# A change to a kernel

A Trainium2 kernel in Tile for eight cores. Each change is traced through the code before it is run; then its result is given, and at the end why.

## The inputs

From the reference program:

~~~python
D_MODEL = 1024
BATCH = 1
SEQ = 512
DEPTH = 1
HEAD_DIM = 64
ATTN_WIDTH = D_MODEL // 2
N_ATTN_HEADS = ATTN_WIDTH // HEAD_DIM
N_KV_HEADS = 2
KV_WIDTH = N_KV_HEADS * HEAD_DIM
WINDOW = 128
BLOCK = 128
ROPE_THETA = 500000.0
ROTARY_DIM = HEAD_DIM // 4
POOL_WINDOWS = (2, 4, 8, 16)
N_POOL_GROUPS = len(POOL_WINDOWS)
POOL_WIDTH = D_MODEL // 2
POOL_GROUP_WIDTH = POOL_WIDTH // N_POOL_GROUPS
MIX_WIDTH = ATTN_WIDTH + POOL_WIDTH
IN_WIDTH = ATTN_WIDTH + 2 * KV_WIDTH + POOL_WIDTH
D_FF = 2816
EPS = 1e-6
kernel_name = 'hybrid_window_gqa_multiscale_pool_macaron'
_drawn_inputs = setup_float32
def setup_float32(seed: int = 0) -> dict:
    key = jax.random.key(0)
    ks = jax.random.split(key, 18)
    f32 = jnp.float32
    L = DEPTH
    def nrm(k, shape, scale):
        return jax.random.normal(k, shape, f32) * scale
    def gain(k, shape, s=0.05):
        return 1.0 + s * jax.random.normal(k, shape, f32)
    return {
        'x': nrm(ks[0], (BATCH, SEQ, D_MODEL), 1.0),
        'ffn1_norm': gain(ks[1], (L, D_MODEL)),
        'ffn1_w_gate': nrm(ks[2], (L, D_MODEL, D_FF), D_MODEL ** -0.5),
        'ffn1_w_up': nrm(ks[3], (L, D_MODEL, D_FF), D_MODEL ** -0.5),
        'ffn1_w_down': nrm(ks[4], (L, D_FF, D_MODEL), D_FF ** -0.5),
        'mix_norm': gain(ks[5], (L, D_MODEL)),
        'w_in': nrm(ks[6], (L, D_MODEL, IN_WIDTH), D_MODEL ** -0.5),
        'sink_logits': nrm(ks[7], (L, N_ATTN_HEADS), 0.5),
        'pool_w': nrm(ks[8], (L, N_POOL_GROUPS, POOL_GROUP_WIDTH, POOL_GROUP_WIDTH), POOL_GROUP_WIDTH ** -0.5),
        'pool_scale': gain(ks[9], (L, POOL_WIDTH), 0.1),
        'w_out': nrm(ks[10], (L, MIX_WIDTH, D_MODEL), MIX_WIDTH ** -0.5),
        'ffn2_norm': gain(ks[11], (L, D_MODEL)),
        'ffn2_w_gate': nrm(ks[12], (L, D_MODEL, D_FF), D_MODEL ** -0.5),
        'ffn2_w_up': nrm(ks[13], (L, D_MODEL, D_FF), D_MODEL ** -0.5),
        'ffn2_w_down': nrm(ks[14], (L, D_FF, D_MODEL), D_FF ** -0.5),
        'final_norm': gain(ks[15], (D_MODEL,)),
    }
def setup_float32(seed=0):
    import zlib
    import numpy as np
    out = dict(_drawn_inputs(seed))
    spreads = {}
    factors = {'sink_logits': 64.0, 'ffn2_norm': 3.277}
    for name, (base, spread) in spreads.items():
        noise = np.random.default_rng([zlib.crc32(name.encode()), seed]).standard_normal(out[name].shape)
        drawn = base * np.exp(spread * noise) if base else spread * noise
        out[name] = jnp.asarray(drawn.astype(out[name].dtype))
    for name, factor in factors.items():
        out[name] = (out[name] * factor).astype(out[name].dtype)
    return out
def setup_inputs():
    return {k: jnp.asarray(v).astype(jnp.bfloat16) for k, v in setup_float32(0).items()}
~~~

## The kernel

This version passes the check below. Parts that the changes do not touch are left out, as marked.

~~~python
import ml_dtypes
import numpy as np
import concourse.bass as bass
from concourse import mybir
from concourse.masks import make_identity
from concourse.replica_groups import get_cc_xor_peer_info
BF = mybir.dt.bfloat16
F32 = mybir.dt.float32
ACT = mybir.ActivationFunctionType
ALU = mybir.AluOpType
AX = mybir.AxisListType
GROUPS = [list(range(8))]
S, D, FS, EPS = 512, 1024, 352, 1e-6
KT = D // 128
MS = (0, 2, 1)
Y1C = [(0, 4), (4, 2), (6, 2)]
X2C = [(0,), (4, 5, 6, 7), (1, 2, 3)]
WINS = (2, 4, 8, 16)
def input_shard_spec():
    t = ("core_a", "core_b", "hbm")
    spec = {}
    for f in ("ffn1", "ffn2"):
        spec[f + "_w_gate"] = (None, None, t)
        spec[f + "_w_up"] = (None, None, t)
        spec[f + "_w_down"] = (None, t, None)
    return spec
def _tables():
    pos = np.arange(S, dtype=np.float64)
    inv = 500000.0 ** (-np.arange(0, 16, 2, dtype=np.float64) / 16)
    ang = pos[:, None] * inv[None, :]
    cos = np.ones((64, S))
    sin = np.zeros((64, S))
    for i in range(16):
        cos[i] = np.cos(ang[:, i % 8])
        sin[i] = np.sin(ang[:, i % 8])
    cos = np.concatenate([cos, cos], 0)
    sin = np.concatenate([sin, sin], 0)
    rope = np.stack([cos, sin, cos / 8, sin / 8], 1)
    rope = rope.reshape(128, 4, 8, 64).transpose(2, 0, 1, 3).astype(np.float32)
    perm = np.zeros((128, 128), np.float32)
    for b in (0, 64):
        for i in range(8):
            perm[b + i + 8, b + i] = -1.0
            perm[b + i, b + i + 8] = 1.0
    mask = np.zeros((8, 128, 320), np.float32)
    band = np.zeros((8, 64, 4, 64), np.float32)
    halo = np.zeros((8, 8, 8, 2, 4, 64), np.float32)
    for r in range(8):
        q = r * 64 + np.arange(128) % 64
        k = (r - 2) * 64 + np.arange(320)
        ok = (np.abs(q[:, None] - k[None, :]) <= 128) & (k >= 0)[None, :] & (k < S)[None, :]
        mask[r] = np.where(ok, 0.0, -1e30)
        for gi, w in enumerate(WINS):
            h = w // 2
            for t in range(64):
                tg = r * 64 + t
                row = np.zeros(S)
                for lo, hi in ((tg - h, tg + h - 1), (tg - h + 1, tg + h)):
                    a, b = max(lo, 0), min(hi + 1, S)
                    row[a:b] += 0.5 / (b - a)
                row[tg] -= 1.0
                band[r, :, gi, t] = row[r * 64:r * 64 + 64]
                if r > 0:
                    halo[r, r - 1, :, 1, gi, t] = row[r * 64 - 8:r * 64]
                if r < 7:
                    halo[r, r + 1, :, 0, gi, t] = row[r * 64 + 64:r * 64 + 72]
    band = band.reshape(8, 64, 2, 2, 64).transpose(0, 2, 1, 3, 4).reshape(8, 128, 2, 64)
    halo = halo.reshape(8, 64, 2, 2, 2, 64).transpose(0, 3, 1, 2, 4, 5).reshape(8, 128, 2, 2, 64)
    b16 = ml_dtypes.bfloat16
    p = np.arange(128)
    half = 0.5 * (p[:, None] % 16 == np.arange(32)[None, :])
    quad = (p[:, None] % 32 == p[None, :] % 32).astype(np.float32)
    return rope, perm.astype(b16), mask.astype(b16), band.astype(b16), halo.astype(b16), half.astype(b16), quad
def kernel(tc, ins, outs):
    nc = tc.nc
    out = outs[0]
    rope_d, perm_d, mask_d, band_d, halo_d, half_d, quad_d = (nc.inline_tensor(a, name=n) for a, n in zip(_tables(), ("t_rope", "t_perm", "t_mask", "t_band", "t_halo", "t_half", "t_quad")))
    ET = mybir.EngineType
    with tc.sbuf_pool(name="sb", bufs=1) as sb, tc.psum_pool(name="ps", bufs=1) as ps:
        def T(shape, dt, name, tag=None):
            return sb.tile(shape, dt, name=name, tag=tag or name)
        def B(i, shape, name, dt=F32):
            return ps.tile(shape, dt, name=name, tag=f"b{i}")
        x_tok = T([128, 4, D], BF, "x_tok")
        ident = T([128, 128], BF, "ident")
        grow_a = T([8, 128], BF, "grow_a")
        grow_b = T([16, 128], BF, "grow_b")
        wg = {f: T([128, KT, 384], BF, f + "g", "wg") for f in ("ffn1",)}
        wu = {f: T([128, KT, FS], BF, f + "u", "wu") for f in ("ffn1",)}
        wd = {f: T([128, 3, D], BF, f + "d") for f in ("ffn1", "ffn2")}
        x_own = T([64, D], BF, "x_own")
        w_in = T([128, KT, 1280], BF, "w_in")
        w_out = T([128, KT, D], BF, "w_out")
        rope = T([128, 4, 64], F32, "rope")
        mask1 = T([128, 320], BF, "mask1")
        mask = T([128, 4, 321], BF, "mask")
        band = T([128, 2, 64], BF, "band")
        halo = T([128, 2, 2, 64], BF, "halo")
        perm = T([128, 128], BF, "perm")
        sink = T([1, 8], BF, "sink")
        pool_w = T([128, 4, 128], BF, "pool_w")
        pool_s = T([128, 512], BF, "pool_s")
        ones = T([128, 128], BF, "ones")
        eps_t = T([128, 1], F32, "eps_t")
        half = T([128, 32], BF, "half")
        quad = T([128, 128], F32, "quad")
        gq = T([128, 256], BF, "gq")
        gf1 = T([128, KT], F32, "gf1")
        gfb = T([128, 16], F32, "gfb")
        kT_all = T([128, 12, 64], BF, "kT_all")
        V2 = T([128, 12, 128], BF, "V2")
        Vw = T([128, 3, 128], BF, "Vw")
        pc_h = [[T([128, 256], BF, f"pc_h{b}{e}") for e in range(2)] for b in range(2)]
        one_f = T([1, 1], F32, "one_f")
        sel = T([8, 4], BF, "sel")
        rz = T([128, 4, 128], BF, "rz")
        qbd = T([128, 4, 128], BF, "qbd")
        y1_dst = [T([128, 4, n * 128], BF, f"y1d{c}") for c, (_, n) in enumerate(Y1C)]
        x2_dst = [T([128, 8, len(c), 64], BF, f"x2d{i}") for i, c in enumerate(X2C)]
        r2_dst = T([128, 8, 64], F32, "r2_dst")
        y2_dst = [T([128, D], BF, f"y2d{c}") for c in range(4)]
        o_dst = [T([128, D], BF, f"o_dst{c}") for c in range(4)]
        shared = [t[:] for t in (*y1_dst, *x2_dst, r2_dst, *y2_dst, kT_all, V2, *pc_h[0], *pc_h[1], *o_dst)]
        warm = T([128, 512], BF, "warm")
        def load(dst, src, after=None):
            d = nc.sync.dma_start(out=dst, in_=src)
            if after is not None:
                tc.add_manual_dep(d.ins, after.ins.name, mybir.DependencyInfo(mybir.DependencyClass.Sync, mybir.DependencyReason.DATA), reason="keeps the DMA queues free for the exchange")
            return d
        def wview(n):
            return ins[n][0].rearrange("(k p) f -> p k f", p=128)
        def load_gu(f, k0, k1, after=None):
            load(wg[f][:, k0:k1, 0:FS], wview(f + "_w_gate")[:, k0:k1], after)
            load(wu[f][:, k0:k1], wview(f + "_w_up")[:, k0:k1], after)
        def load_d(f, after=None):
            d_v = ins[f + "_w_down"][0]
            load(wd[f][:, 0:2], d_v[0:256].rearrange("(k p) d -> p k d", p=128), after)
            load(wd[f][0:64, 2], d_v[256:320], after)
            load(wd[f][96:128, 2], d_v[320:352], after)
        def pack_u(f, k0, k1):
            nc.gpsimd.tensor_copy(wg[f][:, k0:k1, FS:384], wu[f][:, k0:k1, 320:FS])
        def rstd(ps_ap, out_ap, tmp_ap):
            nc.scalar.activation(tmp_ap, ps_ap, ACT.Ln, bias=eps_t[0:ps_ap.shape[0]], scale=1.0 / D)
            return nc.scalar.activation(out_ap, tmp_ap, ACT.Exp, scale=-0.5)
        def mm(o, l, r, start=False, stop=False):
            return nc.tensor.matmul(o, lhsT=l, rhs=r, start=start, stop=stop)
        nc.vector.memset(warm[:], 0.0)
        nc.vector.memset(ones[:], 1.0)
        nc.vector.memset(eps_t[:], EPS)
        nc.vector.memset(one_f[:], 1.0)
        make_identity(nc, ident[:])
        for t in (kT_all, V2):
            nc.gpsimd.memset(t[:, 0:2], 0.0)
            nc.gpsimd.memset(t[:, 10:12], 0.0)
        nc.gpsimd.memset(V2[64:128, 9:10], 0.0)
        for i, t in enumerate(o_dst):
            (nc.vector if i < 2 else nc.gpsimd).memset(t[:].bitcast(F32), 0.0)
        with tc.collective(replica_groups=GROUPS, shared_outs=shared, sems=24) as cc, tc.manual_schedule(engines={ET.PE, ET.Activation, ET.DVE, ET.Pool, ET.SP}):
            nsem = iter(cc.sems)
            def mo(o, l, r, start=False, stop=False):
                return nc.tensor.matmul(o, lhsT=l, rhs=r, start=start, stop=stop, skip_group_check=True)
            def exchange(dst, src, tile=None, **kw):
                s = next(nsem)
                inc = cc.remote_dma_broadcast_einops(dst, src, remote_sem=s, **kw)
                cc.wait_inc(s, inc, acquire=[dst if tile is None else tile[:]])
                return cc.last_trigger
            def heat(bank, n, name):
                w = B(bank, [128, 512], name)
                for i in range(n):
                    mm(w[:], warm[:, 0:128], warm[:], True, True)
# ... lines 171 to 182 left out
            load(w_in[:, :, 512:768], wi_v[:, :, 512:768])
            for i, n in enumerate(("mix_norm", "ffn2_norm")):
                load(grow_b[8 * i:8 * i + 8], ins[n][0].rearrange("(k p) -> k p", p=128))
            load(sink[:], ins["sink_logits"][:, :])
            load(half[:], half_d[:, :])
            pid_sp = nc.sync.partition_id()
            load(x_own[:], ins["x"][0, bass.ds(pid_sp * 64, 64), :])
# ... lines 190 to 194 left out
            load(rope[:], rope_d[bass.ds(pid_sp, 1)].rearrange("o p a t -> p (o a) t"))
            load(perm[:], perm_d[:, :])
            load(band[:], band_d[bass.ds(pid_sp, 1)].rearrange("o p g t -> p (o g) t"))
            load(halo[:], halo_d[bass.ds(pid_sp, 1)].rearrange("o p e g t -> p (o e) g t"))
            load(pool_w[:], ins["pool_w"][0].rearrange("g c d -> c g d"))
            load(pool_s[:], ins["pool_scale"][0].unsqueeze(0).to_broadcast([128, 512]))
            load(w_out[:, 4], wview("w_out")[:, 4])
            hT = T([128, 3, S], BF, "hT")
            for a in (rz[:].rearrange("p t c -> p (t c)"), Vw[64:128, 2], hT[64:96, 2]):
                nc.vector.memset(a.bitcast(F32), 0.0)
            P = [T([128, 384], BF, f"P{j}") for j in range(4)]
# ... lines 206 to 209 left out
            def trans(t):
# ... lines 211 to 218 left out
                nc.scalar.activation(junk[:], x_tok[:, t], ACT.Square, accum_out=ss[:, t:t + 1])
            def gu_mm(f, i, k, rhs, cols=slice(0, S), start=False, stop=False):
                w, o = ((wg, 0), (wg, 128), (wg, 256), (wu, 0), (wu, 128))[i]
                mm(accs[i][:, cols], w[f][:, k, o:o + 128], rhs(0, S), start=start, stop=stop)
            def half_mm(f, h, k, rhs, start, stop):
                nc.tensor.matmul(uB[64 * h:64 * h + 64], lhsT=wu[f][:, k, 256:320], rhs=rhs, start=start, stop=stop, tile_position=(0, 64 * h))
            def gu_tile(t):
                tk = slice(t * 128, t * 128 + 128)
                for k in range(2):
                    for i in (0, 1, 3, 4, 2):
                        gu_mm("ffn1", i, k, lambda lo, hi: xT[:, k, t * 128 + lo // 4:t * 128 + hi // 4], tk, t == 0 and k == 0)
# ... lines 230 to 256 left out
            def xk1(k):
                return lambda lo, hi: xT[:, k, lo:hi]
            def gu_k(f, k, xk, start=False):
                for i in range(5):
                    gu_mm(f, i, k, xk(k), start=start)
            def finish(f, i, ks, xk):
                for k in ks:
                    if i < 5:
                        gu_mm(f, i, k, xk(k), stop=k == ks[-1])
                    else:
                        for h in range(2):
                            half_mm(f, h, k, xk(k)(256 * h, 256 * h + 256), k == ks[0], k == ks[-1])
# ... lines 269 to 279 left out
            def silu2(rb):
                gs = T([128, S], F32, "gs2")
                nc.vector.tensor_mul(gs[0:96], accs[2][0:96], rb[0:96])
                sx = T([128, 256], BF, "sgX")
                sy = T([128, S], BF, "sgY")
                for h in range(2):
                    nc.scalar.activation(sx[64 * h:64 * h + 64], gs[0:64, 256 * h:256 * h + 256], ACT.Silu)
                nc.scalar.activation(sy[96:128], gs[64:96], ACT.Silu)
                return sx, sy
            def silu(m, rb):
                gs = T([128, S], F32, f"gs{m}")
                nc.vector.tensor_mul(gs[:], accs[m][:], rb)
                sg = T([128, S], BF, f"sg{m}")
                nc.scalar.activation(sg[:], gs[:], ACT.Silu)
                return sg
            def up_mul(m, sg):
                nc.vector.tensor_mul(hT[:, m], accs[3 + m][:], sg[:])
# ... lines 297 to 307 left out
            s2 = silu2(rb1[:])
            finish("ffn1", 0, K1, xk1)
            sg0 = silu(0, rb1[:])
            gpb = B(7, [128, 16], "gpb", BF)
            nc.tensor.transpose(gpb[:], grow_b[:], ident[0:16, 0:16])
            nc.scalar.copy(gfb[:], gpb[:])
            skp = B(6, [128, 8], "skp")
            mm(skp[:], ones[0:1, :], sink[:], True, True)
# ... lines 316 to 319 left out
            def diagonal(row):
                nc.gpsimd.tensor_mul(diag[:].rearrange("p (i c) -> p i c", c=4), row.rearrange("p (i c) -> p i c", c=4), ident[:].unsqueeze(2).to_broadcast([128, 128, 4]))
            def columns(name):
                col = T([128, 4], F32, name)
                nc.vector.tensor_reduce(col[:], diag[:].rearrange("p (i c) -> p c i", c=4), axis=AX.X, op=ALU.add)
                return col
# ... lines 326 to 338 left out
            def down_mm(f, o, c, ds, ms):
                for m in ms:
                    mm(o[:], hT[:, m, c::4], wd[f][:, m, ds], start=m == 0, stop=m == 1)
            def evac(dst, src, col, on_act):
                if on_act:
                    return nc.scalar.activation(dst, src, ACT.Copy, scale=col)
                return nc.vector.tensor_scalar(dst, src, col, None, ALU.mult)
# ... lines 346 to 358 left out
            op = [B(6, [128, 4, 64], "opA"), B(7, [128, 4, 64], "opB")]
            for e in range(KT):
                mo(op[e // 4][:, e % 4], x_own[:, e * 128:(e + 1) * 128], ident[0:64, 0:64], start=e % 4 == 0)
            load(w_out[:, 5], wview("w_out")[:, 5], gate["y10"])
            for k in (6, 7):
                load(w_out[:, k], wview("w_out")[:, k], gate[2])
            def load_wo(j, e, after):
                load(w_out[64 * e:64 * e + 64, j:j + 2], ins["w_out"][0, 256 * e + 64 * j:256 * e + 64 * j + 128].rearrange("(j h) d -> h j d", h=64), after)
            load_wo(0, 0, gate[2])
            load_wo(0, 1, gate[2])
            load_wo(2, 0, gate[2])
            nc.gpsimd.tensor_mul(pool_w[:], pool_w[:], pool_s[:].rearrange("p (g d) -> p g d", g=4))
            xg = T([128, KT, 64], BF, "xg")
            sq = T([128, KT, 64], BF, "sq")
            kp = B(4, [128, 64], "kp")
# ... lines 374 to 377 left out
            def h1_sum(c):
                d0, nd = Y1C[c]
                ds = slice(d0, d0 + nd)
                a = op[d0 // 4][:, d0 % 4:d0 % 4 + nd]
                for d in range(nd):
                    for t in range(4):
                        mo(op[d0 // 4][:, d0 % 4 + d, t::4], y1_dst[c][:, t, 128 * d:128 * d + 128], half[:, 0:16], stop=d == nd - 1 and t == 3)
                nc.vector.tensor_mul(xg[:, ds], a, gfb[:, ds].unsqueeze(2).to_broadcast([128, nd, 64]))
                nc.scalar.activation(sq[:, ds], a, ACT.Square)
            def k_mm(c):
                for k in range(Y1C[c][0], sum(Y1C[c])):
                    mm(kp[:], w_in[:, k, 512:640], xg[:, k], start=k == 0, stop=k == KT - 1)
            def st_mm(c):
                for k in range(Y1C[c][0], sum(Y1C[c])):
                    mm(stp[:], ones[:], sq[:, k], start=k == 0, stop=k == KT - 1)
            def p_mm(ks):
                for k in ks:
                    for b in range(2):
                        nc.tensor.matmul(pp[64 * b:64 * b + 64], lhsT=xg[:, k], rhs=w_in[:, k, 768 + 256 * b:1024 + 256 * b], start=k == 0, stop=k == KT - 1, tile_position=(0, 64 * b))
            def q_mm(ks):
                for k in ks:
                    for j in range(4):
                        mm(qp[:, j], w_in[:, k, j * 128:(j + 1) * 128], xg[:, k], start=k == 0 and j == 0, stop=k == KT - 1 and j == 3)
            h1_sum(0)
            h1_sum(1)
            k_mm(0)
            q_mm(range(3))
            h1_sum(2)
            st_mm(0)
            k_mm(1)
            st_mm(1)
            q_mm((3,))
            k_mm(2)
            q_mm((4, 5))
            st_mm(2)
            q_mm((6, 7))
            rb = T([128, 64], F32, "rb")
            lb = T([128, 64], F32, "lb")
            rstd(stp[:], rb[:], lb[:])
            kcs = T([128, 2, 64], BF, "kcs")
            k_src = T([128, 64], BF, "k_src")
            qcs = T([128, 2, 4, 64], BF, "qcs")
            nc.vector.tensor_mul(kcs[:], kp[:].unsqueeze(1).to_broadcast([128, 2, 64]), rope[:, 0:2])
            kr = B(1, [128, 64], "kr")
            mm(kr[:], ident[:], kcs[:, 0], start=True)
            mm(kr[:], perm[:], kcs[:, 1], stop=True)
            p_mm(range(3))
            rcp = B(2, [128, 1], "rcp")
            for b in range(2):
                nc.tensor.matmul(rcp[64 * b:64 * b + 64], lhsT=rb[0:1, :], rhs=one_f[:], start=True, stop=True, tile_position=(0, 64 * b))
            p_mm(range(3, 5))
            rc = T([128, 1], F32, "rc")
            nc.vector.tensor_mul(qcs[:, 0], qp[:], rope[:, 2].unsqueeze(1).to_broadcast([128, 4, 64]))
            nc.vector.tensor_mul(k_src[:], kr[:], rb[:])
            nc.vector.tensor_mul(qcs[:, 1], qp[:], rope[:, 3].unsqueeze(1).to_broadcast([128, 4, 64]))
            nc.vector.tensor_copy(rc[:], rcp[:])
            gate["k"] = exchange(kT_all[:, 2:10], k_src[:], repeat="R p t -> S p R t")
            JO = (0, 2, 1, 3)
            sp = [None] * 4
            def masked(j):
                sp[j] = B((2, 4, 5, 0)[j], [128, 321], f"sp{j}")
                mm(sp[j][:], ident[:], mask[:, j], start=True)
            def score(j):
                mm(sp[j][:, 0:320].rearrange("p (a b) -> p a b", a=5), qbd[:, j], kT_all[:, bass.ds(pid_pe, 5)], stop=True)
            qr = [B(i, [128, 2, 64], f"qr{h}") for h, i in enumerate((4, 1))]
            for h in range(2):
                hs = slice(64 * h, 64 * h + 64)
# ... lines 445 to 448 left out
                for o in range(2):
                    hs = slice(64 * o, 64 * o + 64)
                    nc.vector.tensor_mul(qbd[hs, h::2, hs], qr[h][hs], rb[hs].unsqueeze(1).to_broadcast([64, 2, 64]))
            for k in range(KT):
                for b in range(2):
                    nc.tensor.matmul(vp[64 * b:64 * b + 64], lhsT=xg[:, k], rhs=w_in[:, k, 640 + 64 * b:704 + 64 * b], start=k == 0, stop=k == KT - 1, tile_position=(0, 64 * b))
            masked(0)
            p_mm(range(5, 8))
            v_src = T([128, 64], BF, "v_src")
            nc.scalar.activation(v_src[:], vp[:], ACT.Copy, scale=rc[:])
            pc_src = T([128, 256], BF, "pc_src")
            gate["pc"] = nc.scalar.activation(pc_src[:], pp[:], ACT.Copy, scale=rc[:])
            v_sends = [(V2[lo:lo + 64, sl].rearrange("p r (e f) -> p r e f", e=2), v_src[:].rearrange_multi_partition("(e t) f -> e t f", e=2)) for lo, sl in ((0, slice(2, 10)), (64, slice(1, 9)))]
            gate["v"] = exchange(*v_sends[0], tile=V2, repeat="R e t f -> S t R e f")
            for b in range(2):
                for e in range(2):
                    p0 = 64 * b + 56 * e
                    gate["pch"] = exchange(pc_h[b][e][64 * b:64 * b + 64].rearrange_multi_partition("(r p) f -> r p f", p=8), pc_src[p0:p0 + 8], tile=pc_h[b][e], repeat="R p f -> S R p f")
            exchange(*v_sends[1], tile=V2, repeat="R e t f -> S t R e f")
            nc.gpsimd.tensor_copy(Vw[:, 0:2], V2[:, bass.ds(pid_pool, 4)].rearrange("p (c o) f -> p c o f", o=2)[:, :, 0])
            nc.gpsimd.tensor_copy(Vw[0:64, 2], V2[0:64, bass.ds(pid_pool + 4, 1)].rearrange("p o f -> p (o f)"))
            for j in JO:
                if j != 0:
                    masked(j)
                score(j)
            nm = [T([128, 1], F32, f"nm{j}") for j in range(4)]
            dn = [T([128, 1], F32, f"dn{j}") for j in range(4)]
            PT = [T([128, 3, 128], BF, f"PT{j}") for j in range(4)]
            def smax(j):
                nc.vector.tensor_reduce(nm[j][:], sp[j][:], axis=AX.X, op=ALU.max, negate=True)
                nc.scalar.activation(P[j][:, 0:321], sp[j][:], ACT.Exp, bias=nm[j][:], accum_out=dn[j][:])
            def recip(j):
                nc.vector.reciprocal(dn[j][:], dn[j][:])
            def norm(j):
                nc.vector.tensor_scalar(P[j][:, 0:320], P[j][:, 0:320], dn[j][:], None, ALU.mult)
            pt = {}
            def ptrans(j):
                pt[j] = B((2, 4, 5, 0)[j], [128, 3, 128], f"pt{j}", BF)
                for c in range(3):
                    nc.tensor.transpose(pt[j][:, c], P[j][:, c * 128:c * 128 + 128], ident[:])
                if j == 1:
                    nc.vector.tensor_copy(PT[j][:], pt[j][:])
                else:
                    nc.scalar.copy(PT[j][:], pt[j][:])
# ... lines 493 to 496 left out
            def pv(j):
                g = j % 2
                if j < 2:
                    ap[g] = B((1, 3)[g], [128, 2, 128], f"ap{g}")
                for c in range(3):
                    mm(ap[g][:, j // 2], Vw[:, c], PT[j][:, c], start=c == 0 and j < 2, stop=c == 2 and j >= 2)
            def av(g):
                nc.vector.tensor_copy(aT[0:64, g::2], ap[g][0:64, :, 0:64])
                nc.scalar.copy(aT[64:128, g::2], ap[g][64:128, :, 64:128])
            def proj(k, ds):
                r = pT[:, k - 4] if k >= 4 else aT[:, k]
                for d in ds:
                    mo(op[d // 4][:, d % 4], w_out[:, k, d * 128:(d + 1) * 128], r, stop=k == 3)
            wg["ffn2"] = T([128, KT, 384], BF, "ffn2g", "wg")
            wu["ffn2"] = T([128, KT, FS], BF, "ffn2u", "wu")
            load_wo(2, 1, gate["v"])
            for k in (0, 4, 6, 2):
                load_gu("ffn2", k, k + 2, gate["v"])
            smax(0)
            smax(2)
            smax(1)
            dps = [B(i, [128, 2, 64], f"dps{b}") for b, i in enumerate((1, 3))]
            for b in range(2):
                bs = slice(64 * b, 64 * b + 64)
                for i in range(2):
                    mm(dps[b][:, i], pc_src[bs, 128 * i:128 * i + 128], band[bs, i], start=i == 0)
            for b in range(2):
                bs = slice(64 * b, 64 * b + 64)
                for i in range(2):
                    for e in range(2):
                        mm(dps[b][:, i], pc_h[b][e][bs, 128 * i:128 * i + 128], halo[bs, e, i], stop=i == 1 and e == 1)
            for b in range(2):
                nc.vector.tensor_copy(dT[:, 2 * b:2 * b + 2], dps[b][:])
            heat(2, 2, "heat2")
            recip(0)
            smax(3)
            yps = B(1, [128, 4, 64], "yps")
            for g in range(4):
                mm(yps[:, g], pool_w[:, g], dT[:, g], start=g == 0, stop=g == 3)
            nc.vector.tensor_copy(pT[:], yps[:])
            heat(5, 1, "heat3")
            norm(0)
            recip(2)
            norm(2)
            recip(1)
            proj(4, range(8))
            ptrans(0)
            norm(1)
            recip(3)
            norm(3)
            proj(5, range(8))
            ptrans(2)
            ptrans(1)
            proj(6, range(8))
            ptrans(3)
            pv(0)
            pv(2)
            av(0)
            proj(7, range(8))
            pv(1)
            pv(3)
            av(1)
            for k in (0, 2, 1):
                proj(k, range(8))
            proj(3, (0,))
            for k in (0, 4):
# ... lines 563 to 565 left out
            def g2(d0, nd):
                return gfb[:, 8 + d0:8 + d0 + nd].unsqueeze(2).to_broadcast([128, nd, 64])
            def x2x(i):
                gate["x2"] = exchange(x2_dst[i][:], x2s[i][:], repeat="R p a t -> S p R a t")
# ... lines 570 to 581 left out
            def xk2(k):
                return lambda lo, hi: x2_dst[x2k[k][0]][:, lo // 64:hi // 64, x2k[k][1]]
# ... lines 584 to 618 left out
            F = [B(i, [128, 256], f"F{c}") for c, i in enumerate((6, 7))]
            def f_mm(c, i, l, r, **kw):
                nc.tensor.matmul(F[c][32 * i:32 * i + 32, kw.pop("cols", slice(0, 256))], lhsT=l, rhs=r, tile_position=(0, 32 * i), **kw)
            def f_h2(c):
                for w in (h2hi, h2lo):
                    for e in range(2):
                        for q in range(4):
                            f_mm(c, q, w[:, 2 * q + e, c::4], ident[:], cols=slice(128 * e, 128 * e + 128), start=w is h2hi and e == 0, stop=False)
# ... lines 627 to 634 left out
            finish("ffn2", 4, K2, xk2)
            up_mul(1, sg1)
            nc.scalar.preload_act_table_set("natural_log_exp_and_others")
            y2s = [T([128, D], BF, f"y2s{c}") for c in range(4)]
            osr = [T([128, 256], BF, f"osr{c}") for c in range(4)]
            fg = [T([128, 256], F32, f"fg{c}") for c in range(4)]
            H = (slice(0, 512), slice(512, D))
            def zevac(c, z, ds, on_act):
                evac(y2s[c][:, ds], z[:], rc2[:, c:c + 1], on_act)
            def a2a(c):
                exchange(y2_dst[c][:], y2s[c][:], rearrange="R (S t) f -> S (R t) f")
            def f_y(c):
                for q in range(4):
                    f_mm(c, q, half[:], y2_dst[c][:, 256 * q:256 * q + 256], start=False, stop=True)
                sq3 = T([128, 256], BF, f"sq3{c}")
                ss3 = T([128, 1], F32, f"ss3{c}")
                nc.scalar.activation(sq3[:], F[c][:], ACT.Square, accum_out=ss3[:])
                nc.vector.tensor_mul(fg[c][:], F[c][:], gq[:])
                return ss3
            def f_out(c, ss3, bank):
                st3 = B(bank, [128, 1], f"st3{c}")
                mm(st3[:], quad[:], ss3[:], True, True)
                rc3 = T([128, 1], F32, f"rc3{c}")
                lc3 = T([128, 1], F32, f"lc3{c}")
                rstd(st3[:], rc3[:], lc3[:])
                nc.vector.tensor_scalar(osr[c][:], fg[c][:], rc3[:], None, ALU.mult)
# ... lines 661 to 675 left out
            z30 = B(0, [128, 512], "z30")
            down_mm("ffn2", z30, 3, H[0], MS)
            zevac(3, z30, H[0], True)
            F += [B(3, [128, 256], "F2"), B(5, [128, 256], "F3")]
            f_out(0, ss3[0], 4)
            z31 = [B(i, [128, 256], f"z31{i}") for i in (2, 1)]
            for i in range(2):
                ds = slice(512 + 256 * i, 768 + 256 * i)
                down_mm("ffn2", z31[i], 3, ds, MS)
                zevac(3, z31[i], ds, i == 0)
            a2a(3)
            f_h2(2)
            f_h2(3)
            ss3[1] = f_y(1)
# ... lines 690 to 695 left out
            for arm in tc.SwitchCoreId([ET.Pool]):
# ... lines 697 to 705 left out
                if rank == 0:
                    inc = sum(get_cc_xor_peer_info(arm.logical + r, r, node_id_4=arm.node_id_4).peer_dma_mask.bit_count() for r in range(8))
                    for c in range(4):
                        cc.wait_inc(got[c], inc, acquire=[o_dst[c][:]])
        with tc.If(pid_sp == 0):
            for c in range(4):
                nc.sync.dma_start(out=out[0].rearrange("(i c) d -> c i d", c=4)[c], in_=o_dst[c][:])
~~~

## The check

Each version is built for the chip and then run in the instruction-level simulator with its race detector on. The run must end, and the outputs must be finite and agree with the reference within bounds. A version can fail by a data race, a semaphore race, a deadlock, NaN or inf, wrong values, a read of memory that it has not written, or a refusal by the build. The simulator fills memory that was never written with NaN and refuses most reads of bytes that still belong to an earlier tile. Tile gives a tile its slot at its first write; tiles of one tag take their slots in the order in which the code first writes them, while other ready work may be reordered; a deadlock over slots is found when the kernel is built.

## Change 1, to the kernel above

~~~diff
--- before.py
+++ after.py
@@ -35,8 +35,8 @@
         sin[i] = np.sin(ang[:, i % 8])
     cos = np.concatenate([cos, cos], 0)
     sin = np.concatenate([sin, sin], 0)
-    rope = np.stack([cos, sin, cos / 8, sin / 8], 1)
-    rope = rope.reshape(128, 4, 8, 64).transpose(2, 0, 1, 3).astype(np.float32)
+    rope = np.stack([cos, sin], 1)
+    rope = rope.reshape(128, 2, 8, 64).transpose(2, 0, 1, 3).astype(np.float32)
     perm = np.zeros((128, 128), np.float32)
     for b in (0, 64):
         for i in range(8):
@@ -65,16 +65,17 @@
                 if r < 7:
                     halo[r, r + 1, :, 0, gi, t] = row[r * 64 + 64:r * 64 + 72]
     band = band.reshape(8, 64, 2, 2, 64).transpose(0, 2, 1, 3, 4).reshape(8, 128, 2, 64)
-    halo = halo.reshape(8, 64, 2, 2, 2, 64).transpose(0, 3, 1, 2, 4, 5).reshape(8, 128, 2, 2, 64)
+    halo = halo.reshape(8, 64, 2, 2, 2, 64).transpose(0, 3, 1, 2, 4, 5).reshape(8, 128, 4, 64)
+    band = np.concatenate([band, halo], 2)
     b16 = ml_dtypes.bfloat16
     p = np.arange(128)
     half = 0.5 * (p[:, None] % 16 == np.arange(32)[None, :])
     quad = (p[:, None] % 32 == p[None, :] % 32).astype(np.float32)
-    return rope, perm.astype(b16), mask.astype(b16), band.astype(b16), halo.astype(b16), half.astype(b16), quad
+    return rope, perm.astype(b16), mask.astype(b16), band.astype(b16), half.astype(b16), quad
 def kernel(tc, ins, outs):
     nc = tc.nc
     out = outs[0]
-    rope_d, perm_d, mask_d, band_d, halo_d, half_d, quad_d = (nc.inline_tensor(a, name=n) for a, n in zip(_tables(), ("t_rope", "t_perm", "t_mask", "t_band", "t_halo", "t_half", "t_quad")))
+    rope_d, perm_d, mask_d, band_d, half_d, quad_d = (nc.inline_tensor(a, name=n) for a, n in zip(_tables(), ("t_rope", "t_perm", "t_mask", "t_band", "t_half", "t_quad")))
     ET = mybir.EngineType
     with tc.sbuf_pool(name="sb", bufs=1) as sb, tc.psum_pool(name="ps", bufs=1) as ps:
         def T(shape, dt, name, tag=None):
@@ -84,31 +85,29 @@
         x_tok = T([128, 4, D], BF, "x_tok")
         ident = T([128, 128], BF, "ident")
         grow_a = T([8, 128], BF, "grow_a")
-        grow_b = T([16, 128], BF, "grow_b")
+        grow_b = T([20, 128], BF, "grow_b")
         wg = {f: T([128, KT, 384], BF, f + "g", "wg") for f in ("ffn1",)}
         wu = {f: T([128, KT, FS], BF, f + "u", "wu") for f in ("ffn1",)}
         wd = {f: T([128, 3, D], BF, f + "d") for f in ("ffn1", "ffn2")}
         x_own = T([64, D], BF, "x_own")
         w_in = T([128, KT, 1280], BF, "w_in")
         w_out = T([128, KT, D], BF, "w_out")
-        rope = T([128, 4, 64], F32, "rope")
+        rope = T([128, 2, 64], F32, "rope")
         mask1 = T([128, 320], BF, "mask1")
         mask = T([128, 4, 321], BF, "mask")
-        band = T([128, 2, 64], BF, "band")
-        halo = T([128, 2, 2, 64], BF, "halo")
+        band = T([128, 6, 64], BF, "band")
         perm = T([128, 128], BF, "perm")
         sink = T([1, 8], BF, "sink")
         pool_w = T([128, 4, 128], BF, "pool_w")
-        pool_s = T([128, 512], BF, "pool_s")
         ones = T([128, 128], BF, "ones")
         eps_t = T([128, 1], F32, "eps_t")
         half = T([128, 32], BF, "half")
         quad = T([128, 128], F32, "quad")
         gq = T([128, 256], BF, "gq")
         gf1 = T([128, KT], F32, "gf1")
-        gfb = T([128, 16], F32, "gfb")
+        gfb = T([128, 20], F32, "gfb")
         kT_all = T([128, 12, 64], BF, "kT_all")
-        V2 = T([128, 12, 128], BF, "V2")
+        V2 = [T([128, 12, 128], BF, f"V2{i}") for i in range(2)]
         Vw = T([128, 3, 128], BF, "Vw")
         pc_h = [[T([128, 256], BF, f"pc_h{b}{e}") for e in range(2)] for b in range(2)]
         one_f = T([1, 1], F32, "one_f")
@@ -118,9 +117,9 @@
         y1_dst = [T([128, 4, n * 128], BF, f"y1d{c}") for c, (_, n) in enumerate(Y1C)]
         x2_dst = [T([128, 8, len(c), 64], BF, f"x2d{i}") for i, c in enumerate(X2C)]
         r2_dst = T([128, 8, 64], F32, "r2_dst")
-        y2_dst = [T([128, D], BF, f"y2d{c}") for c in range(4)]
+        y2_dst = [T([128, D if c < 3 else 512], BF, f"y2d{c}") for c in range(5)]
         o_dst = [T([128, D], BF, f"o_dst{c}") for c in range(4)]
-        shared = [t[:] for t in (*y1_dst, *x2_dst, r2_dst, *y2_dst, kT_all, V2, *pc_h[0], *pc_h[1], *o_dst)]
+        shared = [t[:] for t in (*y1_dst, *x2_dst, r2_dst, *y2_dst, kT_all, *V2, *pc_h[0], *pc_h[1], *o_dst)]
         warm = T([128, 512], BF, "warm")
         def load(dst, src, after=None):
             d = nc.sync.dma_start(out=dst, in_=src)
@@ -149,10 +148,9 @@
         nc.vector.memset(eps_t[:], EPS)
         nc.vector.memset(one_f[:], 1.0)
         make_identity(nc, ident[:])
-        for t in (kT_all, V2):
-            nc.gpsimd.memset(t[:, 0:2], 0.0)
-            nc.gpsimd.memset(t[:, 10:12], 0.0)
-        nc.gpsimd.memset(V2[64:128, 9:10], 0.0)
+        for t, lo, hi in ((kT_all[:], 2, 10), (V2[0][0:64], 2, 10), (V2[1][64:128], 1, 9)):
+            nc.gpsimd.memset(t[:, 0:lo], 0.0)
+            nc.gpsimd.memset(t[:, hi:12], 0.0)
         for i, t in enumerate(o_dst):
             (nc.vector if i < 2 else nc.gpsimd).memset(t[:].bitcast(F32), 0.0)
         with tc.collective(replica_groups=GROUPS, shared_outs=shared, sems=24) as cc, tc.manual_schedule(engines={ET.PE, ET.Activation, ET.DVE, ET.Pool, ET.SP}):
@@ -163,6 +161,11 @@
                 s = next(nsem)
                 inc = cc.remote_dma_broadcast_einops(dst, src, remote_sem=s, **kw)
                 cc.wait_inc(s, inc, acquire=[dst if tile is None else tile[:]])
+                return cc.last_trigger
+            def exchanges(sends, **kw):
+                s = next(nsem)
+                inc = sum(cc.remote_dma_broadcast_einops(dst, src, remote_sem=s, **kw) for dst, src, _ in sends)
+                cc.wait_inc(s, inc, acquire=[tile[:] for _, _, tile in sends])
                 return cc.last_trigger
             def heat(bank, n, name):
                 w = B(bank, [128, 512], name)
@@ -183,6 +186,7 @@
             load(w_in[:, :, 512:768], wi_v[:, :, 512:768])
             for i, n in enumerate(("mix_norm", "ffn2_norm")):
                 load(grow_b[8 * i:8 * i + 8], ins[n][0].rearrange("(k p) -> k p", p=128))
+            load(grow_b[16:20], ins["pool_scale"][0].rearrange("(g p) -> g p", p=128))
             load(sink[:], ins["sink_logits"][:, :])
             load(half[:], half_d[:, :])
             pid_sp = nc.sync.partition_id()
@@ -195,10 +199,9 @@
             load(rope[:], rope_d[bass.ds(pid_sp, 1)].rearrange("o p a t -> p (o a) t"))
             load(perm[:], perm_d[:, :])
             load(band[:], band_d[bass.ds(pid_sp, 1)].rearrange("o p g t -> p (o g) t"))
-            load(halo[:], halo_d[bass.ds(pid_sp, 1)].rearrange("o p e g t -> p (o e) g t"))
             load(pool_w[:], ins["pool_w"][0].rearrange("g c d -> c g d"))
-            load(pool_s[:], ins["pool_scale"][0].unsqueeze(0).to_broadcast([128, 512]))
-            load(w_out[:, 4], wview("w_out")[:, 4])
+            for k in (4, 5):
+                load(w_out[:, k], wview("w_out")[:, k])
             hT = T([128, 3, S], BF, "hT")
             for a in (rz[:].rearrange("p t c -> p (t c)"), Vw[64:128, 2], hT[64:96, 2]):
                 nc.vector.memset(a.bitcast(F32), 0.0)
@@ -308,8 +311,8 @@
             s2 = silu2(rb1[:])
             finish("ffn1", 0, K1, xk1)
             sg0 = silu(0, rb1[:])
-            gpb = B(7, [128, 16], "gpb", BF)
-            nc.tensor.transpose(gpb[:], grow_b[:], ident[0:16, 0:16])
+            gpb = B(7, [128, 20], "gpb", BF)
+            nc.tensor.transpose(gpb[:], grow_b[:], ident[0:20, 0:20])
             nc.scalar.copy(gfb[:], gpb[:])
             skp = B(6, [128, 8], "skp")
             mm(skp[:], ones[0:1, :], sink[:], True, True)
@@ -359,15 +362,12 @@
             op = [B(6, [128, 4, 64], "opA"), B(7, [128, 4, 64], "opB")]
             for e in range(KT):
                 mo(op[e // 4][:, e % 4], x_own[:, e * 128:(e + 1) * 128], ident[0:64, 0:64], start=e % 4 == 0)
-            load(w_out[:, 5], wview("w_out")[:, 5], gate["y10"])
             for k in (6, 7):
                 load(w_out[:, k], wview("w_out")[:, k], gate[2])
             def load_wo(j, e, after):
                 load(w_out[64 * e:64 * e + 64, j:j + 2], ins["w_out"][0, 256 * e + 64 * j:256 * e + 64 * j + 128].rearrange("(j h) d -> h j d", h=64), after)
             load_wo(0, 0, gate[2])
             load_wo(0, 1, gate[2])
-            load_wo(2, 0, gate[2])
-            nc.gpsimd.tensor_mul(pool_w[:], pool_w[:], pool_s[:].rearrange("p (g d) -> p g d", g=4))
             xg = T([128, KT, 64], BF, "xg")
             sq = T([128, KT, 64], BF, "sq")
             kp = B(4, [128, 64], "kp")
@@ -398,47 +398,46 @@
                 for k in ks:
                     for j in range(4):
                         mm(qp[:, j], w_in[:, k, j * 128:(j + 1) * 128], xg[:, k], start=k == 0 and j == 0, stop=k == KT - 1 and j == 3)
+            def v_mm(ks):
+                for k in ks:
+                    for b in range(2):
+                        nc.tensor.matmul(vp[64 * b:64 * b + 64], lhsT=xg[:, k], rhs=w_in[:, k, 640 + 64 * b:704 + 64 * b], start=k == 0, stop=k == KT - 1, tile_position=(0, 64 * b))
             h1_sum(0)
             h1_sum(1)
             k_mm(0)
-            q_mm(range(3))
+            q_mm(range(4))
+            k_mm(1)
+            st_mm(0)
+            st_mm(1)
             h1_sum(2)
-            st_mm(0)
-            k_mm(1)
-            st_mm(1)
-            q_mm((3,))
+            p_mm(range(3))
             k_mm(2)
-            q_mm((4, 5))
             st_mm(2)
-            q_mm((6, 7))
+            q_mm(range(4, 8))
             rb = T([128, 64], F32, "rb")
             lb = T([128, 64], F32, "lb")
             rstd(stp[:], rb[:], lb[:])
             kcs = T([128, 2, 64], BF, "kcs")
             k_src = T([128, 64], BF, "k_src")
             qcs = T([128, 2, 4, 64], BF, "qcs")
-            nc.vector.tensor_mul(kcs[:], kp[:].unsqueeze(1).to_broadcast([128, 2, 64]), rope[:, 0:2])
+            nc.vector.tensor_mul(kcs[:], kp[:].unsqueeze(1).to_broadcast([128, 2, 64]), rope[:])
             kr = B(1, [128, 64], "kr")
             mm(kr[:], ident[:], kcs[:, 0], start=True)
             mm(kr[:], perm[:], kcs[:, 1], stop=True)
-            p_mm(range(3))
+            for e in range(2):
+                nc.vector.scalar_tensor_tensor(qcs[:, e], qp[:], 0.125, rope[:, e].unsqueeze(1).to_broadcast([128, 4, 64]), op0=ALU.mult, op1=ALU.mult)
+            nc.vector.tensor_mul(k_src[:], kr[:], rb[:])
+            gate["k"] = exchange(kT_all[:, 2:10], k_src[:], repeat="R p t -> S p R t")
+            v_mm(range(8))
             rcp = B(2, [128, 1], "rcp")
             for b in range(2):
                 nc.tensor.matmul(rcp[64 * b:64 * b + 64], lhsT=rb[0:1, :], rhs=one_f[:], start=True, stop=True, tile_position=(0, 64 * b))
-            p_mm(range(3, 5))
             rc = T([128, 1], F32, "rc")
-            nc.vector.tensor_mul(qcs[:, 0], qp[:], rope[:, 2].unsqueeze(1).to_broadcast([128, 4, 64]))
-            nc.vector.tensor_mul(k_src[:], kr[:], rb[:])
-            nc.vector.tensor_mul(qcs[:, 1], qp[:], rope[:, 3].unsqueeze(1).to_broadcast([128, 4, 64]))
             nc.vector.tensor_copy(rc[:], rcp[:])
-            gate["k"] = exchange(kT_all[:, 2:10], k_src[:], repeat="R p t -> S p R t")
-            JO = (0, 2, 1, 3)
-            sp = [None] * 4
-            def masked(j):
-                sp[j] = B((2, 4, 5, 0)[j], [128, 321], f"sp{j}")
-                mm(sp[j][:], ident[:], mask[:, j], start=True)
-            def score(j):
-                mm(sp[j][:, 0:320].rearrange("p (a b) -> p a b", a=5), qbd[:, j], kT_all[:, bass.ds(pid_pe, 5)], stop=True)
+            v_src = T([128, 64], BF, "v_src")
+            nc.scalar.activation(v_src[:], vp[:], ACT.Copy, scale=rc[:])
+            v_sends = [(V2[i][lo:lo + 64, sl].rearrange("p r (e f) -> p r e f", e=2), v_src[:].rearrange_multi_partition("(e t) f -> e t f", e=2), V2[i]) for i, lo, sl in ((0, 0, slice(2, 10)), (1, 64, slice(1, 9)))]
+            gate["v"] = exchanges(v_sends, repeat="R e t f -> S t R e f")
             qr = [B(i, [128, 2, 64], f"qr{h}") for h, i in enumerate((4, 1))]
             for h in range(2):
                 hs = slice(64 * h, 64 * h + 64)
@@ -449,27 +448,23 @@
                 for o in range(2):
                     hs = slice(64 * o, 64 * o + 64)
                     nc.vector.tensor_mul(qbd[hs, h::2, hs], qr[h][hs], rb[hs].unsqueeze(1).to_broadcast([64, 2, 64]))
-            for k in range(KT):
-                for b in range(2):
-                    nc.tensor.matmul(vp[64 * b:64 * b + 64], lhsT=xg[:, k], rhs=w_in[:, k, 640 + 64 * b:704 + 64 * b], start=k == 0, stop=k == KT - 1, tile_position=(0, 64 * b))
-            masked(0)
-            p_mm(range(5, 8))
-            v_src = T([128, 64], BF, "v_src")
-            nc.scalar.activation(v_src[:], vp[:], ACT.Copy, scale=rc[:])
+            p_mm(range(3, 8))
             pc_src = T([128, 256], BF, "pc_src")
             gate["pc"] = nc.scalar.activation(pc_src[:], pp[:], ACT.Copy, scale=rc[:])
-            v_sends = [(V2[lo:lo + 64, sl].rearrange("p r (e f) -> p r e f", e=2), v_src[:].rearrange_multi_partition("(e t) f -> e t f", e=2)) for lo, sl in ((0, slice(2, 10)), (64, slice(1, 9)))]
-            gate["v"] = exchange(*v_sends[0], tile=V2, repeat="R e t f -> S t R e f")
-            for b in range(2):
-                for e in range(2):
-                    p0 = 64 * b + 56 * e
-                    gate["pch"] = exchange(pc_h[b][e][64 * b:64 * b + 64].rearrange_multi_partition("(r p) f -> r p f", p=8), pc_src[p0:p0 + 8], tile=pc_h[b][e], repeat="R p f -> S R p f")
-            exchange(*v_sends[1], tile=V2, repeat="R e t f -> S t R e f")
-            nc.gpsimd.tensor_copy(Vw[:, 0:2], V2[:, bass.ds(pid_pool, 4)].rearrange("p (c o) f -> p c o f", o=2)[:, :, 0])
-            nc.gpsimd.tensor_copy(Vw[0:64, 2], V2[0:64, bass.ds(pid_pool + 4, 1)].rearrange("p o f -> p (o f)"))
+            pc_sends = [(pc_h[b][e][64 * b:64 * b + 64].rearrange_multi_partition("(r p) f -> r p f", p=8), pc_src[64 * b + 56 * e:64 * b + 56 * e + 8], pc_h[b][e]) for b in range(2) for e in range(2)]
+            gate["pch"] = exchanges(pc_sends, repeat="R p f -> S R p f")
+            nc.gpsimd.tensor_copy(Vw[0:64], V2[0][0:64, bass.ds(pid_pool, 5)][:, 0:5:2])
+            nc.gpsimd.tensor_copy(Vw[64:128, 0:2], V2[1][64:128, bass.ds(pid_pool, 3)][:, 0:3:2])
+            JO = (0, 2, 1, 3)
+            sp = [None] * 4
+            def masked(j):
+                sp[j] = B((2, 4, 5, 0)[j], [128, 321], f"sp{j}")
+                mm(sp[j][:], ident[:], mask[:, j], start=True)
+            def score(j):
+                mm(sp[j][:, 0:320].rearrange("p (a b) -> p a b", a=5), qbd[:, j], kT_all[:, bass.ds(pid_pe, 5)], stop=True)
+            for j in (0, 3, 2, 1):
+                masked(j)
             for j in JO:
-                if j != 0:
-                    masked(j)
                 score(j)
             nm = [T([128, 1], F32, f"nm{j}") for j in range(4)]
             dn = [T([128, 1], F32, f"dn{j}") for j in range(4)]
@@ -509,54 +504,43 @@
                     mo(op[d // 4][:, d % 4], w_out[:, k, d * 128:(d + 1) * 128], r, stop=k == 3)
             wg["ffn2"] = T([128, KT, 384], BF, "ffn2g", "wg")
             wu["ffn2"] = T([128, KT, FS], BF, "ffn2u", "wu")
+            load_wo(2, 0, gate["v"])
             load_wo(2, 1, gate["v"])
             for k in (0, 4, 6, 2):
-                load_gu("ffn2", k, k + 2, gate["v"])
-            smax(0)
-            smax(2)
-            smax(1)
-            dps = [B(i, [128, 2, 64], f"dps{b}") for b, i in enumerate((1, 3))]
+                load_gu("ffn2", k, k + 2, gate["pch"])
+            for j in JO:
+                smax(j)
+            for j in (0, 2):
+                recip(j)
+                norm(j)
+                ptrans(j)
+            dps = B(1, [128, 4, 64], "dps")
             for b in range(2):
                 bs = slice(64 * b, 64 * b + 64)
                 for i in range(2):
-                    mm(dps[b][:, i], pc_src[bs, 128 * i:128 * i + 128], band[bs, i], start=i == 0)
-            for b in range(2):
-                bs = slice(64 * b, 64 * b + 64)
+                    mm(dps[:, 2 * b + i], pc_src[bs, 128 * i:128 * i + 128], band[bs, i], start=b == 0 and i == 0)
                 for i in range(2):
                     for e in range(2):
-                        mm(dps[b][:, i], pc_h[b][e][bs, 128 * i:128 * i + 128], halo[bs, e, i], stop=i == 1 and e == 1)
-            for b in range(2):
-                nc.vector.tensor_copy(dT[:, 2 * b:2 * b + 2], dps[b][:])
-            heat(2, 2, "heat2")
-            recip(0)
-            smax(3)
-            yps = B(1, [128, 4, 64], "yps")
+                        mm(dps[:, 2 * b + i], pc_h[b][e][bs, 128 * i:128 * i + 128], band[bs, 2 + 2 * e + i], stop=b == 1 and i == 1 and e == 1)
+            recip(1)
+            norm(1)
+            ptrans(1)
+            nc.vector.tensor_copy(dT[:], dps[:])
+            recip(3)
+            norm(3)
+            ptrans(3)
+            yps = B(3, [128, 4, 64], "yps")
             for g in range(4):
                 mm(yps[:, g], pool_w[:, g], dT[:, g], start=g == 0, stop=g == 3)
-            nc.vector.tensor_copy(pT[:], yps[:])
-            heat(5, 1, "heat3")
-            norm(0)
-            recip(2)
-            norm(2)
-            recip(1)
-            proj(4, range(8))
-            ptrans(0)
-            norm(1)
-            recip(3)
-            norm(3)
-            proj(5, range(8))
-            ptrans(2)
-            ptrans(1)
-            proj(6, range(8))
-            ptrans(3)
+            nc.vector.tensor_mul(pT[:], yps[:], gfb[:, 16:20].unsqueeze(2).to_broadcast([128, 4, 64]))
             pv(0)
             pv(2)
             av(0)
-            proj(7, range(8))
+            proj(4, range(8))
             pv(1)
             pv(3)
             av(1)
-            for k in (0, 2, 1):
+            for k in (5, 6, 7, 0, 2, 1):
                 proj(k, range(8))
             proj(3, (0,))
             for k in (0, 4):
@@ -635,17 +619,21 @@
             finish("ffn2", 4, K2, xk2)
             up_mul(1, sg1)
             nc.scalar.preload_act_table_set("natural_log_exp_and_others")
-            y2s = [T([128, D], BF, f"y2s{c}") for c in range(4)]
+            y2s = [T([128, D if c < 3 else 512], BF, f"y2s{c}") for c in range(5)]
             osr = [T([128, 256], BF, f"osr{c}") for c in range(4)]
             fg = [T([128, 256], F32, f"fg{c}") for c in range(4)]
             H = (slice(0, 512), slice(512, D))
             def zevac(c, z, ds, on_act):
-                evac(y2s[c][:, ds], z[:], rc2[:, c:c + 1], on_act)
+                evac(y2s[c][:, ds], z[:], rc2[:, min(c, 3):min(c, 3) + 1], on_act)
             def a2a(c):
                 exchange(y2_dst[c][:], y2s[c][:], rearrange="R (S t) f -> S (R t) f")
+            def a2a_last(h, local):
+                s = next(nsem)
+                inc = cc.remote_dma_broadcast_einops(y2_dst[3 + h][:], y2s[3 + h][:], remote_sem=s, local_sem=local, rearrange="R (S t) f -> S (R t) f")
+                cc.wait_inc(s, inc, acquire=[y2_dst[3 + h][:]])
             def f_y(c):
                 for q in range(4):
-                    f_mm(c, q, half[:], y2_dst[c][:, 256 * q:256 * q + 256], start=False, stop=True)
+                    f_mm(c, q, half[:], y2_dst[c][:, 256 * q:256 * q + 256] if c < 3 else y2_dst[3 + q // 2][:, 256 * (q % 2):256 * (q % 2) + 256], start=False, stop=True)
                 sq3 = T([128, 256], BF, f"sq3{c}")
                 ss3 = T([128, 1], F32, f"ss3{c}")
                 nc.scalar.activation(sq3[:], F[c][:], ACT.Square, accum_out=ss3[:])
@@ -676,14 +664,16 @@
             z30 = B(0, [128, 512], "z30")
             down_mm("ffn2", z30, 3, H[0], MS)
             zevac(3, z30, H[0], True)
+            local = next(nsem)
+            a2a_last(0, local)
             F += [B(3, [128, 256], "F2"), B(5, [128, 256], "F3")]
-            f_out(0, ss3[0], 4)
             z31 = [B(i, [128, 256], f"z31{i}") for i in (2, 1)]
             for i in range(2):
                 ds = slice(512 + 256 * i, 768 + 256 * i)
                 down_mm("ffn2", z31[i], 3, ds, MS)
-                zevac(3, z31[i], ds, i == 0)
-            a2a(3)
+                zevac(4, z31[i], slice(256 * i, 256 * i + 256), i == 0)
+            a2a_last(1, local)
+            f_out(0, ss3[0], 4)
             f_h2(2)
             f_h2(3)
             ss3[1] = f_y(1)
@@ -707,6 +697,7 @@
                     inc = sum(get_cc_xor_peer_info(arm.logical + r, r, node_id_4=arm.node_id_4).peer_dma_mask.bit_count() for r in range(8))
                     for c in range(4):
                         cc.wait_inc(got[c], inc, acquire=[o_dst[c][:]])
+            cc.wait_inc(local, 2 * nc.gpsimd.remote_dma_broadcast_local_sem_inc, acquire_for_writing=[y2s[3][:], y2s[4][:]], block_collective=True)
         with tc.If(pid_sp == 0):
             for c in range(4):
-                nc.sync.dma_start(out=out[0].rearrange("(i c) d -> c i d", c=4)[c], in_=o_dst[c][:])
+                o = nc.sync.dma_start(out=out[0].rearrange("(i c) d -> c i d", c=4)[c], in_=o_dst[c][:])
~~~

### Trace

1. Hunks in order.
 - Tables: `rope` goes from 4 planes to 2; `halo` is flattened to 4 and joined to `band` (6 planes).
 - Tiles: `grow_b` [20,128], `gfb` [128,20], `V2` becomes two tiles, `y2_dst` becomes five; `halo` and `pool_s` are gone.
 - Memsets for `kT_all`, `V2[0]`, `V2[1]`.
 - New `exchanges`: several sends on one semaphore.
 - Loads: `pool_scale` into `grow_b[16:20]`; `w_out` 5 earlier; `gpb` [128,20] in bank 7.
 - Mixer: `q_mm`, `k_mm`, `st_mm`, `p_mm`, `v_mm` reordered; `qcs` by `scalar_tensor_tensor`; V sends moved up; masks all placed before scores.
 - Softmax and pool: `dps` becomes one tile in bank 1, `yps` moves to bank 3, pool scale is applied at `pT`, heats dropped.
 - Tail: `y2s` becomes five tiles, `a2a_last` with a shared `local` semaphore, `f_out(0)` later, a final wait on `local`.

2. Tables. `np.stack([cos, sin], 1)` is (128,2,512), so the reshape to (128,2,8,64) fits, and `rope[:]` matches `kcs` [128,2,64]. The halo transpose gives axes r, (b, p), e, i, t; flattening e,i gives plane 2e+i. After the concat it sits at 2+2e+i, which is what `band[bs, 2 + 2 * e + i]` reads: e=0,i=0 is plane 2, e=1,i=1 is plane 5. Correct.

3. Is the 1/8 of the query kept? `scalar_tensor_tensor(qcs[:, e], qp[:], 0.125, rope[:, e]...)` multiplies by 0.125 and then by cos or sin. Its one PSUM tensor input is `qp`; `rope` is in SBUF. Legal, and equal to the old planes 2 and 3.

4. Pool scale. `grow_b` rows 16 to 19 are loaded before the transpose with `ident[0:20, 0:20]`. Output is 20 bf16 columns, an even run, so the two-slot transpose writes fill whole words. `gfb[:, 16:20]` holds scale by output channel d and group g. `yps[:, g]` has d on partitions, so the multiply at `pT` equals scaling the columns of `pool_w`. Closed.

5. V halves. `V2[0][0:64]` is zeroed at slots 0-1 and 10-11 and sent to 2-9. The read is slots pid, pid+2, pid+4: 0,2,4 for pid 0; 3,5,7 for pid 3; 7,9,11 for pid 7. `V2[1][64:128]` is zeroed at 0 and 9-11 and sent to 1-8; reads pid, pid+2 reach 7 and 9. All written. `Vw[64:128, 2]` still comes from the DVE memset. Upper partitions of `V2[0]` and lower ones of `V2[1]` are never read.

6. Shared semaphores. `exchanges` waits once for the sum of its sends' increments: two for V, four for `pc_h`. A partial count cannot meet the full sum, so the Trainium skill's warning about two DMAs on one semaphore (a wait for an intermediate count) does not bite. All destination tiles are in `acquire`. Visible semaphore takers fall: V from 2 to 1, `pc_h` from 4 to 1, the tail from 4 to 6 with `local`. The net is smaller than before against `sems=24`.

7. Accumulation order. `h1_sum(0)` covers k 0-3, so `q_mm(range(4))` has its `xg`; `k_mm(1)` uses k 4-5 after `h1_sum(1)`; `p_mm(range(3))` uses k 0-2. Last ones, `q_mm(range(4, 8))`, follow `h1_sum(2)`. First trips carry `start`, k=7 carries `stop`. The banks of `stp`, `qp`, `vp` and `pp` are in left-out lines; whether the earlier `p_mm` or `v_mm` could block `kr` or `rcp` over a slot cannot be judged. In the old order, `pp` was open across `rcp` (bank 2) and `qr` (banks 4 and 1), so it is in none of those three.

8. Masks. `masked` now runs 0,3,2,1 over banks 2,0,5,4 before any score. Bank 4 held `qr0`, which the `qbd` multiplies free without needing later PE work. Scores need `qbd` anyway. No cycle.

9. The merged `dps`. Old code gave `dps[0]` bank 1 and `dps[1]` bank 3. New code: `dps = B(1, [128, 4, 64], "dps")` and, for each b, `mm(dps[:, 2 * b + i], pc_src[bs, ...], band[bs, i], start=b == 0 and i == 0)`. First, does the single `start` suffice? It clears all four quadrants of bank 1; columns 64-255 then find clear bits and overwrite at the first matmul, and accumulate afterwards. The sums are right on that count.

10. Second question: which rows of the array do these use? For b=0, `bs` is partitions 0-63; for b=1 it is 64-127. Both have K=64 and M=128, so the row tile is at row 0 for b=0 and row 64 for b=1. Each writes 128 partitions of bank 1: b=0 the fp32 columns 0-127, b=1 columns 128-255. Sequence on PE: b=0 has two `band` matmuls and four halo matmuls, the sixth being i=1,e=1 at columns 64-127. The seventh is b=1,i=0 from row tile 64 at columns 128-191, N=64.

11. Does anything separate the sixth from the seventh? No heat, copy or wait lies between them; b=1's operands `pc_src` and `band` were already needed by b=0. PE program order remains. The Trainium skill's PSUM page states that different row tiles cannot access one PSUM bank at the same time, that software must synchronise them, and that such writes into one bank × quadrant raise the collision error at 4 or more fp32 columns; disjoint columns do not help. Its TensorE page shows matmuls on distinct row groups starting about 4 ns apart and running concurrently, so queue order gives no separation. Tile's dependency tracking leaves two TensorE instructions in queue order only, which is not enough across row tiles. So the sixth and seventh matmuls conflict in bank 1, quadrants 0-3, on every core.

12. Are there like pairs elsewhere? `rcp`, `vp`, `pp` and `F` use column tiles, which write different partitions. `yps` uses all 128 rows. Banks 1 and 3 are otherwise orderly: `dps` is copied to `dT` before `pv(0)` takes bank 1, and `yps` is read before `pv(1)` takes bank 3.

13. Tail. `y2s[3]` and `y2s[4]` hold columns 0-511 and 512-1023; `zevac(4, ...)` uses `rc2` column `min(4,3)`=3. `f_y(3)` reads `y2_dst[3 + q // 2]` at 256*(q%2): q=0 and 1 from tile 3, q=2 and 3 from tile 4. Right. `f_out(0)` uses bank 4 and z31 banks 2 and 1, so moving it causes no clash. `local` is waited for at two sends' worth, once both are issued. The handling inside `cc` is not shown.

14. Space: `V2` adds 3072 bytes per partition; `halo`, `pool_s` and `rope` release 2048, and `band` takes 512. The growth is about 1.5 KiB and no total can be formed.

15. Weighing: the table, V, semaphore and tail changes close. The `dps` merge does not: two row tiles write bank 1 back to back with nothing ordering them, on every schedule that keeps this PE program. The forecast is a PSUM bank conflict reported as a race, ahead of the unseen-bank question of step 7.

Verdict before the run: it fails with a data race (chance of passing: 12 in 100).

### Result

The version failed with a data race.

~~~text
concourse.bass_interp.WorkerRaceCondition: Worker process crashed during simulation: 2 (exit code 1), 5 (exit code 1), 7 (exit code 1)
Worker 2 raised bass_rust.PsumBankConflict: PSUM bank conflict (core 1): PE WRITE(dps_769) and the earlier PE WRITE(dps_769) both use PSUM bank 5, partitions 0-31, and nothing orders them: the earlier instruction is PE instruction #636 and engine PE is only synchronized with PE instructions through #612. PSUM collision: two Tensor Engine matmuls from different row tiles (stationary operands at SBUF partitions 0 and 64, tiling mode 64x128) write the same PSUM bank quadrant (partitions 0-127 and 0-127) without ordering. The PE array runs different row tiles of one tiling mode concurrently; on tr [cut]
Prior Instruction I-775 :  PE Matmult out=[dt.float32@dps_769_set+64:[[256, 128], [1, 64]]] in=[dt.bfloat16@band_114_set+320:[[384, 64], [1, 64]], dt.bfloat16@pc_h01_130_set+128:[[256, 64], [1, 128]]] start_tensor_calc=False stop_tensor_calc=False tile_size=(64, 128) tile_position=(0, 0) ldweights=False  layer=timed_kernel
Current Instruction I-776 :  PE Matmult out=[dt.float32@dps_769_set+128:[[256, 128], [1, 64]]] in=[dt.bfloat16@band_114_set+24576:[[384, 64], [1, 64]], dt.bfloat16@pc_src_699_set+16384:[[256, 64], [1, 128]]] start_tensor_calc=False stop_tensor_calc=False tile_size=(64, 128) tile_position=(64, 0) ldweights=False  layer=timed_kernel
Prior Instruction Traceback:
File "kernel.py", line 524, in kernel
mm(dps[:, 2 * b + i], pc_h[b][e][bs, 128 * i:128 * i + 128], band[bs, 2 + 2 * e + i], stop=b == 1 and i == 1 and e == 1)
File "kernel.py", line 145, in mm
return nc.tensor.matmul(o, lhsT=l, rhs=r, start=start, stop=stop)
~~~

## Trying a fix

Steps 10 and 11 found it: I-775 is their sixth matmul (`dps_769` offset 64, row tile 0), I-776 the seventh (offset 128, row tile 64). PE instruction #636 meets PE synchronized only through #612, in PSUM bank 5; the text is cut after "on tr". Each row tile needs its own bank.

~~~diff
--- before.py
+++ after.py
@@ -515,16 +515,17 @@
                 norm(j)
                 ptrans(j)
-            dps = B(1, [128, 4, 64], "dps")
+            dps = [B(i, [128, 2, 64], f"dps{b}") for b, i in enumerate((1, 3))]
             for b in range(2):
                 bs = slice(64 * b, 64 * b + 64)
                 for i in range(2):
-                    mm(dps[:, 2 * b + i], pc_src[bs, 128 * i:128 * i + 128], band[bs, i], start=b == 0 and i == 0)
+                    mm(dps[b][:, i], pc_src[bs, 128 * i:128 * i + 128], band[bs, i], start=i == 0)
                 for i in range(2):
                     for e in range(2):
-                        mm(dps[:, 2 * b + i], pc_h[b][e][bs, 128 * i:128 * i + 128], band[bs, 2 + 2 * e + i], stop=b == 1 and i == 1 and e == 1)
+                        mm(dps[b][:, i], pc_h[b][e][bs, 128 * i:128 * i + 128], band[bs, 2 + 2 * e + i], stop=i == 1 and e == 1)
             recip(1)
             norm(1)
             ptrans(1)
-            nc.vector.tensor_copy(dT[:], dps[:])
+            for b in range(2):
+                nc.vector.tensor_copy(dT[:, 2 * b:2 * b + 2], dps[b][:])
             recip(3)
             norm(3)
~~~

Row tile 0 now writes only the tile of tag `b1`, row tile 64 only that of `b3`, each with its own `start`. Both are copied to `dT` before `yps` takes `b3` and `pv(0)` takes `b1`, so no slot cycle arises, and SBUF and semaphore counts stay put. Projection and the split tail with `local` come after the stop, so a fault there may have been hidden; that risk is moderate beside a sound local cure. Chance of passing: 80 in 100.

The patched version passed the check.

The run passed, which confirms that one PSUM tile per row tile removes the conflict and that the split tail hid no second fault the check can see; the patched version was not run on a chip. The patch cures the fault and adds no wait between the row tiles. A wait that orders the two row tiles would also satisfy the rule, so a bank for each is one cure and not the only one. It gives up the single `dps` tile with its one copy to `dT`: a second bank and a second copy return. No other printed place needs the same mending.

## Why change 1 failed

The deciding rule is on the Trainium skill's PSUM page: different row tiles of one tiling mode may not write one bank × quadrant without synchronisation, and disjoint columns are no protection. Before the change `dps[0]` and `dps[1]` were separate tiles with tags `b1` and `b3`, so each row tile had a bank to itself. A chip could be harmed too: that page measured the collision error at 4 or more fp32 columns per matmul, and these write 64 (this kernel itself not run on a chip).

The trace in hindsight. Step 10 decided it, naming the two matmuls with their columns, and step 11 added that queue order does not separate row tiles. The trace's "bank 1" is the tag `b1`, which the message places in physical bank 5. The counts hold on recount: semaphore takers net minus two, space about 1.5 KiB, V slots up to 11.

Step 7 rested partly on left-out lines for the banks of `stp`, `qp`, `vp` and `pp`, and step 13 on the unseen inside of `cc`. The patched version touches neither place, and its pass settles both doubts for the simulator.

To carry over. When PSUM tiles are merged into one bank, check the start partition and height of the stationary operand of every matmul writing it: K=64 slices at 0 and 64 are different row tiles, and neither disjoint columns nor PE queue order keeps them apart where they are of one tiling mode and write the same quadrant. Separate banks, or a wait that orders the one after the other, do.
